# A change to a kernel

A Trainium2 kernel in Tile. Each change is traced through the code before it is run; then its result is given, and at the end why.

## The inputs

From the reference program:

~~~python
D_MODEL = 1024
BATCH = 1
SEQ = 512
DEPTH = 2
EXPAND = 2
D_INNER = EXPAND * D_MODEL
CHUNK = 128
NORM_EPS = 1e-6
S5_WIDTH = D_INNER // 2
S5_GROUP = 16
S5_GROUPS = S5_WIDTH // S5_GROUP
S5_STATE = 64
SSD_WIDTH = D_INNER - S5_WIDTH
SSD_HEAD_DIM = 64
SSD_HEADS = SSD_WIDTH // SSD_HEAD_DIM
SSD_GROUPS = 2
SSD_REP = SSD_HEADS // SSD_GROUPS
SSD_STATE = 128
SSD_CONV = 4
SSD_CONV_DIM = SSD_WIDTH + 2 * SSD_GROUPS * SSD_STATE
AB_PROJ = D_INNER + S5_WIDTH + SSD_CONV_DIM + SSD_HEADS
RET_HEADS = 4
RET_QK_DIM = D_MODEL // RET_HEADS
RET_V_DIM = D_INNER // RET_HEADS
RET_PROJ = 2 * RET_HEADS * RET_QK_DIM + 2 * D_INNER
ROPE_BASE = 10000.0
N_EVEN = (DEPTH + 1) // 2
N_ODD = DEPTH // 2
kernel_name = 's5_ssd_retention_hybrid'
F32 = jnp.float32
_first_inputs = setup_inputs
_narrow_inputs = setup_inputs
~~~

The reference program's inputs, by name, type and shape:

~~~text
x: float32 [1, 512, 1024]
layer_norm_w: float32 [2, 1024]
ab_w_in: float32 [1, 1024, 4624]
s5_lam_re: float32 [1, 64, 64]
s5_lam_im: float32 [1, 64, 64]
s5_log_dt: float32 [1, 64]
s5_b_re: float32 [1, 64, 64, 16]
s5_b_im: float32 [1, 64, 64, 16]
s5_c_re: float32 [1, 64, 16, 64]
s5_c_im: float32 [1, 64, 16, 64]
s5_d: float32 [1, 1024]
s5_glu_w: float32 [1, 1024, 1024]
s5_glu_b: float32 [1, 1024]
ssd_conv_w: float32 [1, 4, 1536]
ssd_conv_b: float32 [1, 1536]
ssd_dt_bias: float32 [1, 16]
ssd_a_log: float32 [1, 16]
ssd_d: float32 [1, 16]
ssd_norm_w: float32 [1, 1024]
ab_w_out: float32 [1, 2048, 1024]
ret_w_in: float32 [1, 1024, 6144]
ret_gn_w: float32 [1, 2048]
ret_gn_b: float32 [1, 2048]
ret_w_out: float32 [1, 2048, 1024]
final_norm_w: float32 [1024]
~~~

## The kernel

This version passes the check below. Parts that the changes do not touch are left out, as marked.

~~~python
# ... lines 1 to 5 stand in the diff
from concourse import mybir
from concourse.masks import make_identity
from concourse._compat import with_exitstack
F32 = mybir.dt.float32
F32R = mybir.dt.float32r
I32 = mybir.dt.int32
AF = mybir.ActivationFunctionType
ALU = mybir.AluOpType
P = 128
SEQ = 512
D = 1024
KD = D // P
EPS = 1e-6
# ... lines 19 to 24 stand in the diff
LN2_LO = -2.12194440e-4
TWO_PI_1 = 6.28125
TWO_PI_2 = 0.0019350051879882812
TWO_PI_3 = 2.0 * math.pi - 6.28125 - 0.0019350051879882812
@with_exitstack
def trunk_kernel(ctx: ExitStack, tc: tile.TileContext, a: dict, out: bass.AP, dbg=None):
    nc = tc.nc
# ... lines 32 to 38 stand in the diff
    def acc(name):
        return pp.tile([P, 512], F32, name=name, tag="acc", bufs=4)
    def aux(name):
        return pp.tile([P, 512], F32, name=name, tag="aux", bufs=4)
    def dump(key, ap):
        if dbg is not None and key in dbg:
            sp.dma_start(dbg[key], ap)
    def const(name, shape, src=None):
        t = cp.tile(shape, F32, name=name)
# ... lines 48 to 54 stand in the diff
        lo = wp.tile([P, KD, P], F32R, name=name + "l", tag="wl", bufs=2)
        act.activation(h, raw, AF.Copy)
        vec.tensor_tensor(lo, raw, h.bitcast(F32), op=ALU.subtract)
        return h, lo
    def mm3(ps, w, xh, xl, ks=range(KD), start=True, stop=True):
        wh, wl = w
        ks = list(ks)
        for i, k in enumerate(ks):
            pe.matmul(ps, wh[:, k, :], xh[k], start=start and i == 0, stop=False)
            pe.matmul(ps, wh[:, k, :], xl[k], start=False, stop=False)
            pe.matmul(ps, wl[:, k, :], xh[k], start=False, stop=stop and i == len(ks) - 1)
# ... lines 66 to 72 stand in the diff
    vec.memset(ones, 1.0)
    def rsqrt_small(y, ss, n, name):
        ms = sm.tile([P, 4], F32, name=name + "ms", tag="rs_ms", bufs=2)
        vec.tensor_scalar(ms, ss, 1.0 / n, EPS, op0=ALU.mult, op1=ALU.add)
        yi = sm.tile([P, 4], I32, name=name + "yi", tag="rs_yi", bufs=2)
        vec.tensor_scalar(yi, ms.bitcast(I32), 1, None, op0=ALU.logical_shift_right)
        vec.tensor_scalar(yi, yi, -1.0, 1597463007.0, op0=ALU.mult, op1=ALU.add)
        cur = yi.bitcast(F32)
        for it in range(3):
            t = sm.tile([P, 4], F32, name=f"{name}t{it}", tag="rs_t", bufs=2)
# ... lines 83 to 86 left out
    def rstd(sqs, n, name, tmp, bc):
        ps = aux(name + "ps")
        for c in range(NC4):
            for i, s in enumerate(sqs):
                pe.matmul(ps[:, c:c + 1], s[:, c * P:(c + 1) * P], ones[:, 0:1],
                          start=i == 0, stop=i == len(sqs) - 1)
        y = sm.tile([P, 4], F32, name=name + "y", tag="rs_y", bufs=4)
        rsqrt_small(y, ps[:, 0:4], n, name)
        if bc is None:
            return y
        vec.tensor_tensor(tmp.rearrange("p (c l) -> p c l", c=NC4),
                          ident.unsqueeze(1).broadcast_to([P, NC4, P]),
                          y.unsqueeze(2).broadcast_to([P, NC4, P]), op=ALU.mult)
        pb = aux(name + "pb")
        pe.matmul(pb, ones, tmp, start=True, stop=True)
        act.activation(bc, pb, AF.Copy)
        return y
    def t(name, dt=F32):
# ... lines 105 to 143 stand in the diff
        v = sv.tile(sA, F32, name="dt_v")
        vec.tensor_tensor(v, ps_v[:, 0:64].rearrange("p (c h) -> p c h", c=NC4),
                          hpar[:, 0, :].unsqueeze(1).broadcast_to(sA), op=ALU.add)
        e = sv.tile(sA, F32, name="dt_e")
        vec.scalar_tensor_tensor(e, v, -1.0, v, op0=ALU.mult, op1=ALU.max)
        act.activation(e, e, AF.Exp, scale=-1.0)
        ea = sv.tile([P, 16], F32, name="ea")
        act.activation(ea, hpar[:, 1, :], AF.Exp)
        s_ = sv.tile(sA, F32, name="dt_s")
        vec.tensor_scalar(s_, e, 2.0, None, op0=ALU.add)
        vec.reciprocal(s_, s_)
        vec.tensor_tensor(s_, s_, e, op=ALU.mult)
        z = sv.tile(sA, F32, name="dt_z")
        vec.tensor_tensor(z, s_, s_, op=ALU.mult)
        q = sv.tile(sA, F32, name="dt_q")
        vec.tensor_scalar(q, z, 1.0 / 15, None, op0=ALU.mult)
        for n in (13, 11, 9, 7, 5, 3):
            vec.scalar_tensor_tensor(q, q, 1.0 / n, z, op0=ALU.add, op1=ALU.mult)
        vec.scalar_tensor_tensor(q, q, 1.0, s_, op0=ALU.add, op1=ALU.mult)
        vec.tensor_scalar(v, v, 0.0, None, op0=ALU.max)
        dtn = sv.tile(sA, F32, name="dtn")
        vec.scalar_tensor_tensor(dtn, q, 2.0, v, op0=ALU.mult, op1=ALU.add)
        da = sv.tile(sA, F32, name="da")
# ... lines 167 to 174 stand in the diff
        aT = t("aT")[0:16].rearrange("p (c l) -> p c l", c=NC4)
# ... lines 176 to 201 stand in the diff
            cs = slice(c * P, (c + 1) * P)
            ps_cb = aux(f"cb{c}")
            for gr in range(2):
                pe.matmul(ps_cb[:, gr * P:(gr + 1) * P], bT[gr][:, cs], cT[gr][:, cs], start=True, stop=True)
# ... lines 206 to 218 stand in the diff
                    pe.transpose(ps_b[:, gr * P:(gr + 1) * P], bT[gr][:, cs], ident)
                bn = sv.tile([P, 2, P], F32, name=f"bn{c}", tag="bn", bufs=2)
# ... lines 221 to 244 stand in the diff
                    nprev = t(f"prev{c}{gr}")
                    if c == 0:
                        act.activation(nprev, ps_s, AF.Copy)
                    else:
                        vec.tensor_tensor(nprev.rearrange("p (h d) -> p h d", d=64),
                                          prev[gr].rearrange("p (h d) -> p h d", d=64),
                                          cd.unsqueeze(2).broadcast_to([P, 8, 64]), op=ALU.mult)
                        vec.tensor_tensor(nprev, nprev, ps_s, op=ALU.add)
                if c > 0:
                    act.activation(abc, abc, AF.Exp)
                    pool.tensor_tensor(abc, abc, cT[gr][:, cs].unsqueeze(1).broadcast_to([P, 8, P]), op=ALU.mult)
                ps_y = aux(f"y{c}{gr}")
                for pr in range(4):
# ... lines 258 to 264 stand in the diff
                    m = 4 * gr + pr
                    vec.scalar_tensor_tensor(yb[m][:, cs], xbc[m][:, cs], chp[:, 0, m:m + 1],
# ... lines 267 to 299 stand in the diff
                m = 4 * gr + i
                vec.scalar_tensor_tensor(yb[m], yb[m], chp[:, 1, m:m + 1], rg, op0=ALU.mult, op1=ALU.mult)
                h, lo = t(f"ybh{m}", F32R), t(f"ybl{m}", F32R)
# ... lines 303 to 344 stand in the diff
        t1, t2 = conj_tmp
        eng.tensor_tensor(t1, xr, yr, op=ALU.mult)
        eng.tensor_tensor(t2, xi, yi, op=ALU.mult)
        eng.tensor_tensor(orr, t1, t2, op=ALU.subtract)
        eng.tensor_tensor(t1, xr, yi, op=ALU.mult)
        eng.tensor_tensor(t2, xi, yr, op=ALU.mult)
        eng.tensor_tensor(oi, t1, t2, op=ALU.add)
    def s5_params(lctx, sv, cp, fp):
        W = 64
        cnt = [0]
        def s(name=None, w=W):
            cnt[0] += 1
            return sv.tile([P, w], F32, name=f"s5s{cnt[0]}", tag="s5s", bufs=14)
        pr = sv.tile([P, 3, W], F32, name="s5p")
        sp.dma_start(pr, a["s5p"])
        def exp_parts(x):
# ... lines 361 to 364 left out
            vec.tensor_scalar(n, n, MAGIC, None, op0=ALU.subtract)
# ... lines 366 to 379 left out
        vec.tensor_tensor(dt, em, sf, op=ALU.add)
# ... lines 381 to 384 left out
        vec.tensor_tensor(xa, lr, dt, op=ALU.mult)
        sf, em = exp_parts(xa)
        mag = s()
        vec.tensor_tensor(mag, em, sf, op=ALU.add)
        em1 = s()
        vec.scalar_tensor_tensor(em1, sf, -1.0, em, op0=ALU.add, op1=ALU.add)
        th = s()
        vec.tensor_tensor(th, li, dt, op=ALU.mult)
        n = s()
        vec.tensor_scalar(n, th, 0.5 / math.pi, MAGIC, op0=ALU.mult, op1=ALU.add)
        vec.tensor_scalar(n, n, MAGIC, None, op0=ALU.subtract)
# ... lines 396 to 402 left out
        vec.tensor_tensor(zz, hh, hh, op=ALU.mult)
        qq = sv.tile([P, 2 * W], F32, name="s5qq")
        vec.tensor_scalar(qq, zz, 1.0 / math.factorial(13), None, op0=ALU.mult)
        for k in (11, 9, 7, 5, 3):
            sg = 1.0 if (k // 2) % 2 == 0 else -1.0
            vec.scalar_tensor_tensor(qq, qq, sg / math.factorial(k), zz, op0=ALU.add, op1=ALU.mult)
        vec.scalar_tensor_tensor(qq, qq, 1.0, hh, op0=ALU.add, op1=ALU.mult)
        sh, ch = qq[:, 0:W], qq[:, W:]
# ... lines 411 to 414 left out
        vec.scalar_tensor_tensor(st, sh, 2.0, ch, op0=ALU.mult, op1=ALU.mult)
        vec.tensor_tensor(pw[:, 1, 1, :], st, mag, op=ALU.mult)
        vec.scalar_tensor_tensor(nr, sh, -2.0, sh, op0=ALU.mult, op1=ALU.mult)
        vec.tensor_tensor(nr, nr, mag, op=ALU.mult)
        vec.tensor_tensor(nr, nr, em1, op=ALU.add)
        vec.tensor_scalar(pw[:, 1, 0, :], nr, 1.0, None, op0=ALU.add)
        den, t1, t2 = s(), s(), s()
        vec.tensor_tensor(den, lr, lr, op=ALU.mult)
        vec.tensor_tensor(t1, li, li, op=ALU.mult)
        vec.tensor_tensor(den, den, t1, op=ALU.add)
        vec.reciprocal(den, den)
        cf = sv.tile([P, 2, W], F32, name="s5cf")
        ai = pw[:, 1, 1, :]
        vec.tensor_tensor(t1, nr, lr, op=ALU.mult)
        vec.tensor_tensor(t2, ai, li, op=ALU.mult)
        vec.tensor_tensor(t1, t1, t2, op=ALU.add)
        vec.tensor_tensor(cf[:, 0, :], t1, den, op=ALU.mult)
        vec.tensor_tensor(t1, ai, lr, op=ALU.mult)
        vec.tensor_tensor(t2, nr, li, op=ALU.mult)
        vec.tensor_tensor(t1, t1, t2, op=ALU.subtract)
# ... lines 435 to 437 left out
        for lo_, n_ in ((1, 1), (2, 2), (4, 4)):
            base = pw[:, lo_, :, :]
            sh_ = [P, n_, W]
            cmul(vec, (pw[:, lo_ + 1:lo_ + 1 + n_, 0, :], pw[:, lo_ + 1:lo_ + 1 + n_, 1, :]),
                 (pw[:, 1:1 + n_, 0, :], pw[:, 1:1 + n_, 1, :]),
                 (base[:, 0, :].unsqueeze(1).broadcast_to(sh_), base[:, 1, :].unsqueeze(1).broadcast_to(sh_)),
                 sh_, "pw", (cm1[:, 0:n_, :], cm2[:, 0:n_, :]))
        al = f0(fp, "s5al", [P, 8, 2, 32])
        sb = [P, 8, 32]
        cmul(vec, (al[:, :, 0, :], al[:, :, 1, :]),
             (pw[:, 1:9, 0, 32:64], pw[:, 1:9, 1, 32:64]),
             (cf[:, 0, 32:64].unsqueeze(1).broadcast_to(sb), cf[:, 1, 32:64].unsqueeze(1).broadcast_to(sb)),
             sb, "al", (cm1[:, :, 0:32], cm2[:, :, 0:32]))
        al_d = dp.tile([8, 2, P, 32], F32, name="al_d")
        sp.dma_start(al_d.rearrange("k c q f -> q (k c) f"), al.rearrange("p k c f -> p (k c) f"))
        a8 = sv.tile([P, 2, 2, 32], F32, name="s5a8")
# ... lines 454 to 457 left out
        dump("pw", pw), dump("cf", cf)
        return dict(pw=pw, al_d=al_d, cf=cf, a8=a8)
    def f0(fp, name, shape):
        return fp.tile(shape, F32, name=name, tag="f")
    def s5_early(s5, f):
        kd = dp.tile([4, P, 2, 256], F32, name="kd")
        zt = f("s5z", [P, 2, P])
        pool.memset(zt, 0.0)
# ... lines 466 to 472 stand in the diff
        for j in range(4):
            U = f(f"U{j}", [P, 16, NK])
            for tt in range(T5):
                sp.dma_start(U[16 * tt:16 * tt + 16],
                             u_d[tt, 256 * j:256 * j + 256, :].rearrange("(g c) k -> c g k", c=16))
            Us.append(U)
            alt, bt = [], []
            for c in range(2):
                al = f(f"al{j}{c}", [P, 2, 16, 32])
                for tt in range(T5):
                    src = s5["al_d"][T5 - 1 - tt, c, :, :].rearrange("(h g) f -> h g f", h=2)[:, 16 * j:16 * j + 16, :]
                    sp.dma_start(al[16 * tt:16 * tt + 16].rearrange("p h g f -> p h (g f)"),
                                 src.rearrange("h g f -> h (g f)").partition_broadcast(16))
                b = f(f"b{j}{c}", [P, 2, 16, 32])
                sp.dma_start(b, a["s5bP"][j, c])
                alt.append(al), bt.append(b)
            pss = [aux(f"S{j}{c}") for c in range(2)]
            for par in range(2):
                gs = slice(8 * par, 8 * par + 8)
                Pt = f(f"P{j}{par}", [P, 8, 2, 2, 32])
                for c, (i0, i1, op) in enumerate((((0, 0), (1, 1), ALU.subtract), ((0, 1), (1, 0), ALU.add))):
                    tm = f(f"tm{j}{par}{c}", [P, 2, 2, 8, 32])
                    eng = pool if c else vec
                    eng.tensor_tensor(tm[:, 0], alt[i0[0]][:, :, gs, :], bt[i0[1]][:, :, gs, :], op=ALU.mult)
                    eng.tensor_tensor(tm[:, 1], alt[i1[0]][:, :, gs, :], bt[i1[1]][:, :, gs, :], op=ALU.mult)
                    eng.tensor_tensor(Pt[:, :, c, :, :].rearrange("p g h f -> p h g f"), tm[:, 0], tm[:, 1], op=op)
                for i in range(8):
                    for c in range(2):
                        pe.matmul(pss[c][64 * par:64 * par + 64, i * NK:(i + 1) * NK],
                                  Pt[:, i, c].rearrange("p h f -> p (h f)"), U[:, 8 * par + i, :],
                                  start=True, stop=True)
# ... lines 504 to 509 stand in the diff
            m2 = sv.tile([P, 2, 32], F32, name=f"sn{k}", tag="sm2", bufs=2)
            vec.tensor_tensor(m2[:, 0], a8[:, 1, 0], X[:, 1, :, k], op=ALU.mult)
            vec.tensor_tensor(m2[:, 1], a8[:, 1, 1], X[:, 0, :, k], op=ALU.mult)
# ... lines 513 to 588 stand in the diff
                sp.dma_start(u.rearrange("p (t k) -> p t k", t=T5),
                             u_d[:, (2 * j + par) * P:(2 * j + par + 1) * P, :].rearrange("t c k -> c t k"))
                uj.append(u.rearrange("p (t k) -> p t k", t=T5))
            yp = [t(f"yp{j}{par}") for par in range(2)]
# ... lines 593 to 599 stand in the diff
                        uj[par][:, 4 * th:4 * th + 4, :], chp[:, 2, 2 * j + par:2 * j + par + 1],
                        ps_t.rearrange("p (t r k) -> p t r k", t=4, r=2)[:, :, par, :], op0=ALU.mult, op1=ALU.add)
            for par in range(2):
                y = t(f"y5{j}{par}")
                act.activation(y.rearrange("p (k t) -> p t k", t=T5),
                               yp[par].rearrange("p (t k) -> p t k", t=T5), AF.Gelu_apprx_tanh)
# ... lines 606 to 616 stand in the diff
        dect = []
        for h in range(4):
            d = tt_(f"dect{h}")
            sp.dma_start(d, a["dect"][h])
            dect.append(d)
        hh, hl, sq = [], [], []
# ... lines 623 to 635 stand in the diff
        vec.tensor_copy(rnat, y_)
        vec.tensor_tensor(cosT, cosT, rbc, op=ALU.mult)
        vec.tensor_tensor(sinT, sinT, rbc, op=ALU.mult)
        def proj(src, name):
            ps = acc(name)
            mm3(ps, ld_w(src, name), hh, hl)
            return ps
        def rot(h, which):
            pe_, po_ = (proj(a["w_qk"][h, which, i], f"qk{h}{which}{i}") for i in range(2))
            r = []
            for i, (x0, x1, op) in enumerate(((pe_, po_, ALU.subtract), (po_, pe_, ALU.add))):
                t1, t2 = tt_(f"rt{h}{which}{i}"), tt_(f"ru{h}{which}{i}")
                vec.tensor_tensor(t1, x0, cosT, op=ALU.mult)
                vec.tensor_tensor(t2, x1, sinT, op=ALU.mult)
                pool.tensor_tensor(t1, t1, t2, op=op)
                r.append(t1)
            return r
        def qkv(h):
            q = rot(h, 0)
# ... lines 655 to 666 stand in the diff
                        kk = 2 * qd + i
                        pe.matmul(ps[c], hh[kk][:, cs], wh[:, i, :], start=kk == 0, stop=False)
                        pe.matmul(ps[c], hh[kk][:, cs], wl[:, i, :], start=False, stop=False)
                        pe.matmul(ps[c], hl[kk][:, cs], wh[:, i, :], start=False, stop=kk == KD - 1)
            v = []
            for c in range(NC4):
                x = tt_(f"v{h}{c}s")
                mu = sm.tile([P, 1], F32, name=f"mu{h}{c}", tag="mu", bufs=4)
                act.activation(x, ps[c], AF.Identity, scale=rnat[:, c:c + 1], accum_out=mu)
                vec.tensor_scalar(mu, mu, -1.0 / 512, None, op0=ALU.mult)
                vec.tensor_scalar(x, x, mu, None, op0=ALU.add)
                v.append(x)
            sc = []
            for s in range(NC4):
                n = SEQ - s * P
                x = tt_(f"sc{h}{s}")
                pss = aux(f"sc{h}{s}p")
# ... lines 684 to 686 left out
                sc.append(x)
            o, sqs = [], []
            for vt in range(4):
                pso = aux(f"o{h}{vt}p")
# ... lines 691 to 696 left out
                act.activation(sx, x, AF.Square)
                if vt:
                    pool.tensor_tensor(sqs[0], sqs[0], sx, op=ALU.add)
                o.append(x), sqs.append(sx)
            ro, dgo = tt_(f"ro{h}"), tt_(f"dgo{h}")
            rstd(sqs[:1], 512, f"rso{h}", dgo, ro)
# ... lines 703 to 706 left out
        def gate(h, o):
            yh, yl = [], []
            for vt in range(4):
                m = 4 * h + vt
                ps = proj(a["w_g"][m], f"g{m}")
                g = tt_(f"g{m}s")
                vec.tensor_tensor(g, ps, rbc, op=ALU.mult)
                act.activation(g, g, AF.Silu)
                vec.scalar_tensor_tensor(g, o[vt], gnp[:, 1, m:m + 1], g, op0=ALU.add, op1=ALU.mult)
                th, tl = t(f"yh{m}", F32R), t(f"yl{m}", F32R)
                split(g, th, tl)
                yh.append(th), yl.append(tl)
            return yh, yl
        def outp(hf, yh, yl, done):
# ... lines 721 to 727 stand in the diff
        g0 = gate(0, o0)
        o2 = qkv(2)
        g1 = gate(1, o1)
        o3 = qkv(3)
        outp(0, g0[0] + g1[0], g0[1] + g1[1], lambda m: None)
        g2 = gate(2, o2)
        g3 = gate(3, o3)
        fin = [[tt_(f"fin{c}{i}") for i in range(2)] for c in range(NC4)]
        sqf = []
        def done(m):
            s = tt_(f"fs{m}")
            act.activation(s, hT[m], AF.Square)
            if m:
                pool.tensor_tensor(sqf[0], sqf[0], s, op=ALU.add)
            sqf.append(s)
            pst = aux(f"ft{m}")
            for c in range(NC4):
# ... lines 745 to 751 stand in the diff
            for i in range(2):
                (vec.tensor_scalar(fin[c][i], fin[c][i], rf[:, c:c + 1], None, op0=ALU.mult) if i else
                 act.activation(fin[c][i], fin[c][i], AF.Identity, scale=rf[:, c:c + 1]))
                sp.dma_start(out[c * P:(c + 1) * P, i * 512:(i + 1) * 512], fin[c][i])
    with ExitStack() as l0:
        layer0(l0)
    with ExitStack() as l1:
# ... lines 759 to 762 left out
def _layout(i):
    x = np.asarray
    r = {}
    r["xT"] = x(i["x"])[0].T.reshape(KD, P, SEQ)
    r["lnw"] = x(i["layer_norm_w"]).reshape(2, KD, P).transpose(2, 0, 1)
    w = x(i["ab_w_in"])[0]
    r["w_za"] = _tiles(w[:, 0:1024], KD, 8)
    r["w_zb"] = _tiles(w[:, 1024:2048], KD, 8)
    r["w_u"] = _tiles(w[:, 2048:3072], KD, 8)
    r["w_xbc"] = _tiles(w[:, 3072:4608], KD, 12)
    wd = np.zeros((D, P), np.float32)
    wd[:, 0:16] = w[:, 4608:4624]
    r["w_dt"] = _tiles(wd, KD, 1)[0]
    cw = x(i["ssd_conv_w"])[0].reshape(4, 12, P).transpose(2, 1, 0)
    cb = x(i["ssd_conv_b"])[0].reshape(12, P).T[:, :, None]
# ... lines 778 to 782 left out
    par = np.stack([x(i["s5_lam_re"])[0], x(i["s5_lam_im"])[0],
                    np.broadcast_to(x(i["s5_log_dt"])[0][:, None], (64, 64))])
    pa = par.reshape(3, 4, 2, 8, 64).transpose(2, 4, 0, 1, 3).reshape(P, 3, 32)
    pb = par.reshape(3, 64, 2, 32).transpose(2, 1, 0, 3).reshape(P, 3, 32)
# ... lines 787 to 804 left out
    th = (np.arange(SEQ, dtype=np.float32)[None, :] * ang[:, None]).astype(np.float64)
# ... lines 806 to 826 left out
~~~

## The check

Each version is built for the chip and then run in the instruction-level simulator with its race detector on. The run must end, and the outputs must be finite and agree with the reference within bounds. A version can fail by a data race, a semaphore race, a deadlock, NaN or inf, wrong values, a read of memory that it has not written, or a refusal by the build. The simulator fills memory that was never written with NaN and refuses most reads of bytes that still belong to an earlier tile. Tile gives a tile its slot at its first write; tiles of one tag take their slots in the order in which the code first writes them, while other ready work may be reordered; a deadlock over slots is found when the kernel is built.

## Change 1, to the kernel above

~~~diff
--- before.py
+++ after.py
@@ -1,5 +1,5 @@
 import math
-from contextlib import ExitStack
+from contextlib import ExitStack, contextmanager
 import numpy as np
 import concourse.bass as bass
 import concourse.tile as tile
@@ -19,6 +19,7 @@
 NC4 = SEQ // P
 T5 = 8
 NK = SEQ // T5
+TB, FB, QB = 43, 11, 40
 MAGIC = 12582912.0
 LOG2E = 1.4426950408889634
 LN2_HI = 0.693359375
@@ -32,7 +33,7 @@
     vec, act, pool, pe, sp = nc.vector, nc.scalar, nc.gpsimd, nc.tensor, nc.sync
     cp = ctx.enter_context(tc.tile_pool(name="cp", bufs=1))
     wp = ctx.enter_context(tc.tile_pool(name="wp", bufs=2))
-    tp = ctx.enter_context(tc.tile_pool(name="tp", bufs=40))
+    tp = ctx.enter_context(tc.tile_pool(name="tp", bufs=TB))
     sm = ctx.enter_context(tc.tile_pool(name="sm", bufs=1))
     pp = ctx.enter_context(tc.tile_pool(name="pp", bufs=4, space=bass.MemoryType.PSUM))
     dp = ctx.enter_context(tc.tile_pool(name="dp", bufs=1, space=bass.MemoryType.DRAM))
@@ -48,7 +49,22 @@
         if src is not None:
             sp.dma_start(t, src)
         return t
+    wcount = [0]
+    @contextmanager
+    def rank(v):
+        old = tc.cur_priority
+        tc.cur_priority = v
+        yield
+        tc.cur_priority = old
+    def rank_w():
+        wcount[0] += 1
+        return rank(-2000000 + 20 * wcount[0])
+    def rank_e():
+        return rank(-1000000 + 20 * wcount[0])
     def ld_w(src, name):
+        with rank_w():
+            return ld_w_(src, name)
+    def ld_w_(src, name):
         raw = wp.tile([P, KD, P], F32, name=name + "w", tag="raw", bufs=3)
         sp.dma_start(raw, src)
         h = wp.tile([P, KD, P], F32R, name=name + "h", tag="wh", bufs=2)
@@ -66,7 +82,7 @@
     def split(src, th, tl):
         act.activation(th, src, AF.Copy)
         vec.tensor_tensor(tl, src, th.bitcast(F32), op=ALU.subtract)
-    lnw = const("lnw", [P, 2, KD], a["lnw"])
+    lnw = const("lnw", [P, 2, KD])
     ident = cp.tile([P, P], F32, name="ident")
     make_identity(nc, ident)
     ones = cp.tile([P, P], F32, name="ones")
@@ -105,39 +121,62 @@
         return tp.tile([P, SEQ], dt, name=name, tag="t")
     hT = []
     def layer0(lctx):
-        fp = lctx.enter_context(tc.tile_pool(name="fp", bufs=12))
+        fp = lctx.enter_context(tc.tile_pool(name="fp", bufs=FB))
         cv = lctx.enter_context(tc.tile_pool(name="cv", bufs=2))
         xp = lctx.enter_context(tc.tile_pool(name="xp", bufs=1))
         sv = lctx.enter_context(tc.tile_pool(name="sv", bufs=1))
         def f(name, shape, dt=F32):
             return fp.tile(shape, dt, name=name, tag="f")
         xh, xl, sq = [], [], []
-        for k in range(KD):
-            x = t(f"x{k}")
-            sp.dma_start(x, a["xT"][k])
-            w = lnw[:, 0, k:k + 1]
-            h, lo, s = t(f"xh{k}", F32R), t(f"xl{k}", F32R), t(f"xs{k}")
-            act.activation(h, x, AF.Identity, scale=w)
-            vec.scalar_tensor_tensor(lo, x, w, h.bitcast(F32), op0=ALU.mult, op1=ALU.subtract)
-            act.activation(s, x, AF.Square)
-            xh.append(h), xl.append(lo), sq.append(s)
         def proj(src, name):
             ps = acc(name)
             mm3(ps, ld_w(src, name), xh, xl)
             return ps
+        w0 = ld_w(a["w_u"][0], "u0")
+        xs = []
+        with rank(-1500000):
+            for k in range(KD):
+                x = t(f"x{k}")
+                sp.dma_start(x, a["xT"][k])
+                xs.append(x)
+            sp.dma_start(lnw, a["lnw"])
+            for k in range(KD):
+                w = lnw[:, 0, k:k + 1]
+                h, lo = t(f"xh{k}", F32R), t(f"xl{k}", F32R)
+                act.activation(h, xs[k], AF.Identity, scale=w)
+                vec.scalar_tensor_tensor(lo, xs[k], w, h.bitcast(F32), op0=ALU.mult, op1=ALU.subtract)
+                xh.append(h), xl.append(lo)
+        for k in range(KD):
+            act.activation(xs[k], xs[k], AF.Square)
+            if k:
+                pool.tensor_tensor(xs[0], xs[0], xs[k], op=ALU.add)
+        rbc = cp.tile([P, SEQ], F32, name="rbc0")
+        dg = t("dg0")
+        rstd(xs[:1], D, "rs0", dg, rbc)
         tri = const("tri", [P, P], a["tri"])
         cvw = const("cvw", [P, 12, 5], a["cvw"])
         hpar = const("hpar", [P, 2, 16], a["hpar"])
         chp = const("chp", [P, 4, KD], a["chp"])
+        u_d = dp.tile([T5, D, NK], F32, name="u_d")
+        for m in range(8):
+            if m:
+                ps = proj(a["w_u"][m], f"u{m}")
+            else:
+                ps = acc("u0")
+                mm3(ps, w0, xh, xl)
+            with rank_e():
+                us = t(f"us{m}")
+                vec.tensor_tensor(us.rearrange("p (t k) -> p t k", t=T5),
+                                  ps.rearrange("p (k t) -> p t k", t=T5),
+                                  rbc.rearrange("p (k t) -> p t k", t=T5), op=ALU.mult)
+                sp.dma_start(u_d[:, m * P:(m + 1) * P, :].rearrange("t c k -> c t k"),
+                             us.rearrange("p (t k) -> p t k", t=T5))
+        s5 = s5_params(lctx, sv, cp, fp)
         ps_dt = proj(a["w_dt"], "dt")
-        rbc = cp.tile([P, SEQ], F32, name="rbc0")
-        dg = t("dg0")
-        for c in range(1, KD):
-            pool.tensor_tensor(sq[0], sq[0], sq[c], op=ALU.add)
-        rstd(sq[:1], D, "rs0", dg, rbc)
         sA = [P, NC4, 16]
         vT = t("vT")[0:16]
-        vec.tensor_tensor(vT, ps_dt[0:16], rbc[0:16], op=ALU.mult)
+        with rank_e():
+            vec.tensor_tensor(vT, ps_dt[0:16], rbc[0:16], op=ALU.mult)
         ps_v = aux("ps_v")
         for c in range(NC4):
             pe.transpose(ps_v[:, c * 16:(c + 1) * 16], vT[:, c * P:(c + 1) * P], ident[0:16, 0:16])
@@ -167,8 +206,8 @@
         vec.scalar_tensor_tensor(da, dtn, -1.0, ea.unsqueeze(1).broadcast_to(sA), op0=ALU.mult, op1=ALU.mult)
         ps_a = aux("ps_a")
         pe.matmul(ps_a[:, 0:64], tri, da.rearrange("p c h -> p (c h)"), start=True, stop=True)
-        acs = sv.tile(sA, F32, name="acs")
-        vec.tensor_copy(acs.rearrange("p c h -> p (c h)"), ps_a[:, 0:64])
+        nacs = sv.tile(sA, F32, name="nacs")
+        vec.tensor_scalar(nacs.rearrange("p c h -> p (c h)"), ps_a[:, 0:64], -1.0, None, op0=ALU.mult)
         ps_at = aux("ps_at")
         for c in range(NC4):
             pe.matmul(ps_at[0:16, c * P:(c + 1) * P], da[:, c, :], tri, start=True, stop=True)
@@ -176,26 +215,34 @@
         vec.tensor_copy(aT.rearrange("p c l -> p (c l)"), ps_at[0:16])
         at_d = dp.tile([NC4, 16, P], F32, name="at_d")
         sp.dma_start(at_d.rearrange("c h l -> h c l"), aT)
-        dump("acs", acs), dump("dtn", dtn)
-        xsb = xp.tile([P, KD, SEQ], F32, name="xsb", tag="big")
+        dump("dtn", dtn)
+        s5_early(s5, f)
+        X, U = s5_state(s5, f, xp, sv, u_d)
         xbc = []
         for m in range(12):
             ps = proj(a["w_xbc"][m], f"xbc{m}")
-            pad = cv.tile([P, SEQ + 3], F32, name=f"pad{m}", tag="pad")
-            pool.memset(pad[:, 0:3], 0.0)
-            vec.tensor_tensor(pad[:, 3:], ps, rbc, op=ALU.mult)
-            g = xsb[:, m, :] if m < 8 else t(f"cva{m}")
+            with rank_e():
+                pad = cv.tile([P, SEQ + 3], F32, name=f"pad{m}", tag="pad")
+                pool.memset(pad[:, 0:3], 0.0)
+                vec.tensor_tensor(pad[:, 3:], ps, rbc, op=ALU.mult)
+            g = t(f"cva{m}")
             act.activation(g, pad[:, 0:SEQ], AF.Identity, scale=cvw[:, m, 0:1], bias=cvw[:, m, 4:5])
             for j in range(1, 4):
                 vec.scalar_tensor_tensor(g, pad[:, j:j + SEQ], cvw[:, m, j:j + 1], g,
                                          op0=ALU.mult, op1=ALU.add)
             act.activation(g, g, AF.Silu)
             xbc.append(g)
-            if m == 2:
-                s5 = s5_params(lctx, sv, cp, fp)
         dump("xs0", xbc[0]), dump("xs11", xbc[11])
         bT, cT = xbc[8:10], xbc[10:12]
-        s5_early(s5, f)
+        s5_scan(s5, X, sv)
+        z_d = dp.tile([16, P, SEQ], F32, name="z_d")
+        for w, o in ((a["w_zb"], 0), (a["w_za"], 8)):
+            for m in range(8):
+                ps = proj(w[m], f"z{o + m}")
+                with rank_e():
+                    zt = t(f"z{o + m}s")
+                    vec.tensor_tensor(zt, ps, rbc, op=ALU.mult)
+                    sp.dma_start(z_d[o + m], zt)
         yb = [t(f"yb{m}") for m in range(8)]
         prev = [None, None]
         for c in range(NC4):
@@ -206,13 +253,6 @@
             cbm = sv.tile([P, 2, P], F32, name=f"cbm{c}", tag="cbm", bufs=2)
             vec.tensor_tensor(cbm, ps_cb[:, 0:256].rearrange("p (g l) -> p g l", g=2),
                               tri.unsqueeze(1).broadcast_to([P, 2, P]), op=ALU.mult)
-            xdt = f(f"xdt{c}", [P, 16, 64])
-            for hf in range(2):
-                ps_x = aux(f"px{c}{hf}")
-                for i in range(4):
-                    pe.transpose(ps_x[:, i * P:(i + 1) * P], xbc[4 * hf + i][:, cs], ident)
-                vec.tensor_tensor(xdt[:, 8 * hf:8 * hf + 8, :], ps_x.rearrange("p (h d) -> p h d", d=64),
-                                  dtn[:, c, 8 * hf:8 * hf + 8].unsqueeze(2).broadcast_to([P, 8, 64]), op=ALU.mult)
             if c < NC4 - 1:
                 ps_b = aux(f"pb{c}")
                 for gr in range(2):
@@ -221,24 +261,29 @@
                 act.activation(bn.rearrange("p g l -> p (g l)"), ps_b[:, 0:256], AF.Copy)
             for gr in range(2):
                 hs = slice(8 * gr, 8 * gr + 8)
+                xdt = t(f"xdt{c}{gr}").rearrange("p (h d) -> p h d", d=64)
+                ps_x = aux(f"px{c}{gr}")
+                for i in range(4):
+                    pe.transpose(ps_x[:, i * P:(i + 1) * P], xbc[4 * gr + i][:, cs], ident)
+                vec.tensor_tensor(xdt, ps_x.rearrange("p (h d) -> p h d", d=64),
+                                  dtn[:, c, hs].unsqueeze(2).broadcast_to([P, 8, 64]), op=ALU.mult)
                 abc = f(f"abc{c}{gr}", [P, 8, P])
                 sp.dma_start(abc, at_d[c, hs, :].partition_broadcast(P))
                 dec = f(f"dec{c}{gr}", [P, 8, P])
                 for i in range(8):
-                    vec.tensor_scalar(dec[:, i, :], abc[:, i, :], acs[:, c, 8 * gr + i:8 * gr + i + 1], 0.0,
-                                      op0=ALU.subtract, op1=ALU.min)
-                act.activation(dec, dec, AF.Exp)
-                vec.tensor_tensor(dec, dec, cbm[:, gr, :].unsqueeze(1).broadcast_to([P, 8, P]), op=ALU.mult)
+                    act.activation(dec[:, i, :], abc[:, i, :], AF.Exp, bias=nacs[:, c, 8 * gr + i:8 * gr + i + 1])
+                vec.scalar_tensor_tensor(dec, dec, 1.0, cbm[:, gr, :].unsqueeze(1).broadcast_to([P, 8, P]),
+                                         op0=ALU.min, op1=ALU.mult)
                 nprev = None
                 if c < NC4 - 1:
                     ds = sv.tile([P, 8], F32, name=f"ds{c}{gr}", tag="ds", bufs=2)
                     cd = sv.tile([P, 8], F32, name=f"cd{c}{gr}", tag="cd", bufs=2)
-                    vec.tensor_tensor(ds, abc[:, :, P - 1], acs[:, c, hs], op=ALU.subtract)
+                    vec.tensor_tensor(ds, abc[:, :, P - 1], nacs[:, c, hs], op=ALU.add)
                     act.activation(ds, ds, AF.Exp)
                     if c > 0:
                         act.activation(cd, abc[:, :, P - 1], AF.Exp)
                     xds = t(f"xds{c}{gr}")
-                    pool.tensor_tensor(xds.rearrange("p (h d) -> p h d", d=64), xdt[:, hs, :],
+                    pool.tensor_tensor(xds.rearrange("p (h d) -> p h d", d=64), xdt,
                                        ds.unsqueeze(2).broadcast_to([P, 8, 64]), op=ALU.mult)
                     ps_s = aux(f"st{c}{gr}")
                     pe.matmul(ps_s, bn[:, gr, :], xds, start=True, stop=True)
@@ -258,7 +303,7 @@
                     for hh in range(2):
                         i = 2 * pr + hh
                         o = ps_y[64 * hh:64 * hh + 64, pr * P:(pr + 1) * P]
-                        pe.matmul(o, xdt[:, 8 * gr + i, :], dec[:, i, :], start=True, stop=c == 0)
+                        pe.matmul(o, xdt[:, i, :], dec[:, i, :], start=True, stop=c == 0)
                         if c > 0:
                             pe.matmul(o, prev[gr][:, 64 * i:64 * i + 64], abc[:, i, :], start=False, stop=True)
                 for pr in range(4):
@@ -267,33 +312,19 @@
                                              ps_y[:, pr * P:(pr + 1) * P], op0=ALU.mult, op1=ALU.add)
                 prev[gr] = nprev
         dump("yb0", yb[0]), dump("yb5", yb[5])
-        u_d = dp.tile([T5, D, NK], F32, name="u_d")
-        for m in range(8):
-            ps = proj(a["w_u"][m], f"u{m}")
-            us = t(f"us{m}")
-            vec.tensor_tensor(us.rearrange("p (t k) -> p t k", t=T5),
-                              ps.rearrange("p (k t) -> p t k", t=T5),
-                              rbc.rearrange("p (k t) -> p t k", t=T5), op=ALU.mult)
-            sp.dma_start(u_d[:, m * P:(m + 1) * P, :].rearrange("t c k -> c t k"),
-                         us.rearrange("p (t k) -> p t k", t=T5))
-        X, U = s5_scan(s5, f, xp, sv, u_d)
-        for gr in range(2):
-            for i in range(4):
-                m = 4 * gr + i
-                ps = proj(a["w_zb"][m], f"zb{m}")
-                zt = t(f"zb{m}s")
-                vec.tensor_tensor(zt, ps, rbc, op=ALU.mult)
-                act.activation(zt, zt, AF.Silu)
-                pool.tensor_tensor(yb[m], yb[m], zt, op=ALU.mult)
         ybh, ybl = [], []
         for gr in range(2):
             sqs = []
             for i in range(4):
-                s = t(f"ybs{gr}{i}")
-                act.activation(s, yb[4 * gr + i], AF.Square)
+                m = 4 * gr + i
+                zt = t(f"zb{m}r")
+                sp.dma_start(zt, z_d[m])
+                act.activation(zt, zt, AF.Silu)
+                pool.tensor_tensor(yb[m], yb[m], zt, op=ALU.mult)
+                act.activation(zt, yb[m], AF.Square)
                 if i:
-                    pool.tensor_tensor(sqs[0], sqs[0], s, op=ALU.add)
-                sqs.append(s)
+                    pool.tensor_tensor(sqs[0], sqs[0], zt, op=ALU.add)
+                sqs.append(zt)
             rg, dgg = t(f"rg{gr}"), t(f"dgg{gr}")
             rstd(sqs[:1], 512, f"rsg{gr}", dgg, rg)
             for i in range(4):
@@ -303,42 +334,43 @@
                 split(yb[m], h, lo)
                 ybh.append(h), ybl.append(lo)
         dump("ybn0", yb[0])
+        y5 = s5_out(s5, f, t, sv, u_d, X, U, chp)
+        dump("y50", y5[0]), dump("y55", y5[5])
         for m in range(KD):
             ps = acc(f"ob{m}")
             mm3(ps, ld_w(a["w_o0"][m, 1], f"ob{m}"), ybh, ybl)
-            x = t(f"xr{m}")
-            sp.dma_start(x, a["xT"][m])
-            vec.tensor_tensor(x, ps, x, op=ALU.add)
-            hT.append(x)
-        za = []
-        for m in range(8):
-            ps = proj(a["w_za"][m], f"za{m}")
-            zt = t(f"za{m}s")
-            vec.tensor_tensor(zt, ps, rbc, op=ALU.mult)
-            act.activation(zt, zt, AF.Silu)
-            za.append(zt)
-        y5 = s5_out(s5, f, t, sv, u_d, X, U, chp)
-        dump("y50", y5[0]), dump("y55", y5[5])
-        y5h, y5l = [], []
+            with rank_e():
+                x = t(f"xr{m}")
+                sp.dma_start(x, a["xT"][m])
+                vec.tensor_tensor(x, ps, x, op=ALU.add)
+                hT.append(x)
+        y5h, y5l, za = [], [], []
         for m in range(8):
             h, lo = t(f"y5h{m}", F32R), t(f"y5l{m}", F32R)
             split(y5[m], h, lo)
             y5h.append(h), y5l.append(lo)
+        for m in range(8):
+            zt = t(f"za{m}r")
+            sp.dma_start(zt, z_d[8 + m])
+            act.activation(zt, zt, AF.Silu)
+            pool.tensor_tensor(zt, zt, y5[m], op=ALU.mult)
+            za.append(zt)
         yah, yal = [], []
         for m in range(8):
             ps = acc(f"gl{m}")
             mm3(ps, ld_w(a["w_glu"][m], f"gl{m}"), y5h, y5l)
-            sg = t(f"sg{m}")
-            act.activation(sg, ps, AF.Sigmoid, bias=chp[:, 3, m:m + 1])
-            pool.tensor_tensor(za[m], za[m], y5[m], op=ALU.mult)
-            vec.tensor_tensor(sg, sg, za[m], op=ALU.mult)
-            h, lo = t(f"yah{m}", F32R), t(f"yal{m}", F32R)
-            split(sg, h, lo)
+            with rank_e():
+                sg = t(f"sg{m}")
+                act.activation(sg, ps, AF.Sigmoid, bias=chp[:, 3, m:m + 1])
+                vec.tensor_tensor(sg, sg, za[m], op=ALU.mult)
+                h, lo = t(f"yah{m}", F32R), t(f"yal{m}", F32R)
+                split(sg, h, lo)
             yah.append(h), yal.append(lo)
         for m in range(KD):
             ps = acc(f"oa{m}")
             mm3(ps, ld_w(a["w_o0"][m, 0], f"oa{m}"), yah, yal)
-            vec.tensor_tensor(hT[m], hT[m], ps, op=ALU.add)
+            with rank_e():
+                vec.tensor_tensor(hT[m], hT[m], ps, op=ALU.add)
             dump(f"h{m}", hT[m])
     def cmul(eng, o, x, y, shape, name, conj_tmp):
         (orr, oi), (xr, xi), (yr, yi) = o, x, y
@@ -466,7 +498,7 @@
         for j in range(4):
             sp.dma_start(kd[j, :, :, 0:P], zt)
         s5["kd"] = kd
-    def s5_scan(s5, f, xp, sv, u_d):
+    def s5_state(s5, f, xp, sv, u_d):
         X = xp.tile([P, 2, 32, NK], F32, name="X", tag="big")
         pool.memset(X[:, :, :, 0:1], 0.0)
         Us = []
@@ -504,6 +536,8 @@
             for c in range(2):
                 act.activation(X[:, c, 8 * j:8 * j + 8, 1:NK],
                                pss[c].rearrange("p (g k) -> p g k", k=NK)[:, :, 0:NK - 1], AF.Copy)
+        return X, Us
+    def s5_scan(s5, X, sv):
         a8 = s5["a8"]
         for k in range(1, NK - 1):
             m1 = sv.tile([P, 2, 32], F32, name=f"sm{k}", tag="sm1", bufs=2)
@@ -513,76 +547,86 @@
             vec.tensor_tensor(m1, a8[:, 0], X[:, :, :, k], op=ALU.mult)
             vec.tensor_tensor(m2, m2, X[:, :, :, k + 1], op=ALU.add)
             vec.tensor_tensor(X[:, :, :, k + 1], m1, m2, op=ALU.add)
-        dump("X", X)
-        return X, Us
     def s5_out(s5, f, t, sv, u_d, X, Us, chp):
         pw, kd, cf = s5["pw"], s5["kd"], s5["cf"]
-        sA = [P, 32, 16]
-        bA, ct = f("s5bA", [P, 2, 32, 16]), f("s5c", [P, 2, 32, 16])
-        sp.dma_start(bA, a["s5bA"])
-        sp.dma_start(ct, a["s5c"])
-        c0 = cf[:, 0, 0:32].unsqueeze(2).broadcast_to(sA)
-        c1 = cf[:, 1, 0:32].unsqueeze(2).broadcast_to(sA)
-        cm = f("s5cm", [P, 2, 32, 16])
-        bd = []
-        for ci, (x0, x1, op) in enumerate(((bA[:, 0], bA[:, 1], ALU.subtract), (bA[:, 1], bA[:, 0], ALU.add))):
-            d = f(f"s5bd{ci}", [P, 32, 32])
-            pool.memset(d, 0.0)
-            vec.tensor_tensor(cm[:, 0], c0, x0, op=ALU.mult)
-            vec.tensor_tensor(cm[:, 1], c1, x1, op=ALU.mult)
-            for par in range(2):
-                q = slice(64 * par, 64 * par + 64)
-                vec.tensor_tensor(d[q, :, 16 * par:16 * par + 16], cm[q, 0], cm[q, 1], op=op)
-            bd.append(d)
+        sH = [P, 16, 16]
+        bAh, ct, nct, bd = [], [], [], []
+        for ci in range(2):
+            x, y = t(f"s5bA{ci}"), t(f"s5ct{ci}")
+            x, y = (q.rearrange("p (g c) -> p g c", c=16) for q in (x, y))
+            sp.dma_start(x, a["s5bA"][:, ci])
+            sp.dma_start(y, a["s5c"][:, ci])
+            bAh.append(x), ct.append(y)
         nct = t("nct").rearrange("p (g c) -> p g c", c=16)
-        vec.tensor_scalar(nct, ct[:, 0], -1.0, None, op0=ALU.mult)
+        vec.tensor_scalar(nct, ct[0], -1.0, None, op0=ALU.mult)
+        cm = t("s5cm").rearrange("p (i g c) -> p i g c", i=2, c=16)
+        for gh in range(2):
+            gl = slice(16 * gh, 16 * gh + 16)
+            c0 = cf[:, 0, gl].unsqueeze(2).broadcast_to(sH)
+            c1 = cf[:, 1, gl].unsqueeze(2).broadcast_to(sH)
+            for ci, op in enumerate((ALU.subtract, ALU.add)):
+                d = t(f"s5bd{gh}{ci}").rearrange("p (g c) -> p g c", c=32)
+                pool.memset(d, 0.0)
+                vec.tensor_tensor(cm[:, 0], c0, bAh[ci][:, gl], op=ALU.mult)
+                vec.tensor_tensor(cm[:, 1], c1, bAh[1 - ci][:, gl], op=ALU.mult)
+                for par in range(2):
+                    q = slice(64 * par, 64 * par + 64)
+                    vec.tensor_tensor(d[q, :, 16 * par:16 * par + 16], cm[q, 0], cm[q, 1], op=op)
+                bd.append(d)
         y5 = []
         for j in range(4):
             O = []
             ps_k = aux(f"K{j}")
-            for hf in range(2):
-                gs = slice(8 * j + 4 * hf, 8 * j + 4 * hf + 4)
-                o = f(f"O{j}{hf}", [P, 4, 2, T5, 16])
-                tm = f(f"ot{j}{hf}", [P, 2, 4, T5 * 16])
-                sh = [P, 4, T5, 16]
+            for qt in range(4):
+                gs = slice(8 * j + 2 * qt, 8 * j + 2 * qt + 2)
+                o = t(f"O{j}{qt}").rearrange("p (g c l) -> p g c l", g=2, c=2)
+                sh = [P, 2, T5, 16]
                 def cb(x):
                     return x.unsqueeze(2).broadcast_to(sh)
                 def pb(c):
                     return pw[:, 0:T5, c, gs].rearrange("p k g -> p g k").unsqueeze(3).broadcast_to(sh)
-                for c, (x0, x1, p0, p1) in enumerate(((ct[:, 0, gs], ct[:, 1, gs], 0, 1),
-                                                      (nct[:, gs], ct[:, 1, gs], 1, 0))):
+                for c, (x0, x1, p0, p1) in enumerate(((ct[0][:, gs], ct[1][:, gs], 0, 1),
+                                                      (nct[:, gs], ct[1][:, gs], 1, 0))):
+                    tm = t(f"ot{j}{qt}{c}").rearrange("p (i g l) -> p i g l", i=2, g=2)
+                    eng = pool if c else vec
                     tv = [tm[:, i].rearrange("p g (k c) -> p g k c", c=16) for i in range(2)]
-                    for gg in range(4):
-                        pool.tensor_tensor(tv[0][:, gg], cb(x0)[:, gg], pb(p0)[:, gg], op=ALU.mult)
-                        pool.tensor_tensor(tv[1][:, gg], cb(x1)[:, gg], pb(p1)[:, gg], op=ALU.mult)
-                    pool.tensor_tensor(o[:, :, c].rearrange("p g k c -> p g (k c)"), tm[:, 0], tm[:, 1], op=ALU.subtract)
+                    eng.tensor_tensor(tv[0], cb(x0), pb(p0), op=ALU.mult)
+                    eng.tensor_tensor(tv[1], cb(x1), pb(p1), op=ALU.mult)
+                    eng.tensor_tensor(o[:, :, c], tm[:, 0], tm[:, 1], op=ALU.subtract)
                 O.append(o)
-                for q in range(4):
+                for i in range(2):
+                    q, hf = 2 * (qt % 2) + i, qt // 2
+                    gp = 8 * j + 4 * hf + q
                     for c in range(2):
-                        pe.matmul(ps_k[32 * q:32 * q + 32, hf * P:(hf + 1) * P], bd[c][:, 8 * j + 4 * hf + q, :],
-                                  o[:, q, c].rearrange("p k c -> p (k c)"), start=c == 0, stop=c == 1)
+                        pe.matmul(ps_k[32 * q:32 * q + 32, hf * P:(hf + 1) * P], bd[2 * (gp // 16) + c][:, gp % 16, :],
+                                  o[:, i, c], start=c == 0, stop=c == 1)
             ks = sv.tile([P, 2, P], F32, name=f"ks{j}", tag="ks", bufs=2)
             act.activation(ks.rearrange("p g l -> p (g l)"), ps_k[:, 0:256], AF.Copy)
             sp.dma_start(kd[j, :, :, P:], ks)
-            Tp = [f(f"T{j}{hf}", [P, 8, P]) for hf in range(2)]
-            for hf in range(2):
+            Tp = []
+            for qt in range(4):
+                x = t(f"T{j}{qt}").rearrange("p (q l) -> p q l", l=P)
+                hf, q0 = qt // 2, 64 * (qt % 2)
                 for tt in range(T5):
-                    src = kd[j, :, hf, P - 16 * tt:2 * P - 16 * tt].rearrange("(q c) l -> c q l", c=16)
-                    sp.dma_start(Tp[hf][16 * tt:16 * tt + 16], src)
-            ysb = f(f"ysb{j}", [P, T5, 8, 16])
+                    src = kd[j, q0:q0 + 64, hf, P - 16 * tt:2 * P - 16 * tt].rearrange("(q c) l -> c q l", c=16)
+                    sp.dma_start(x[16 * tt:16 * tt + 16], src)
+                Tp.append(x)
+            ysb = [t(f"ysb{j}{th}").rearrange("p (t i c) -> p t i c", t=4, c=16) for th in range(2)]
             for hf in range(2):
                 ps_y = aux(f"Y{j}{hf}")
                 for i in range(4):
                     gp = 8 * j + 4 * hf + i
+                    qt = 2 * hf + i // 2
                     for par in range(2):
                         q = slice(64 * par, 64 * par + 64)
                         dst = ps_y[q, i * P:(i + 1) * P]
-                        pe.matmul(dst, Us[j][:, 8 * par + 4 * hf + i, :], Tp[hf][:, 2 * i + par, :], start=True, stop=False)
                         for c in range(2):
-                            pe.matmul(dst, X[q, c, gp, :], O[hf][q, i, c].rearrange("p k c -> p (k c)"),
-                                      start=False, stop=c == 1)
-                act.activation(ysb[:, :, 4 * hf:4 * hf + 4, :],
-                               ps_y.rearrange("p (i t c) -> p t i c", i=4, t=T5), AF.Copy)
+                            pe.matmul(dst, X[q, c, gp, :], O[qt][q, i % 2, c], start=c == 0, stop=False)
+                        pe.matmul(dst, Us[j][:, 8 * par + 4 * hf + i, :], Tp[qt][:, 2 * (i % 2) + par, :],
+                                  start=False, stop=True)
+                for th in range(2):
+                    act.activation(ysb[th][:, :, 4 * hf:4 * hf + 4, :],
+                                   ps_y.rearrange("p (i t c) -> p t i c", i=4, t=T5)[:, 4 * th:4 * th + 4], AF.Copy)
             uj = []
             for par in range(2):
                 u = t(f"ur{j}{par}")
@@ -593,7 +637,7 @@
             for th in range(2):
                 ps_t = aux(f"Yt{j}{th}")
                 for i in range(4):
-                    pe.transpose(ps_t[:, i * P:(i + 1) * P], ysb[:, 4 * th + i].rearrange("p i c -> p (i c)"), ident)
+                    pe.transpose(ps_t[:, i * P:(i + 1) * P], ysb[th][:, i].rearrange("p i c -> p (i c)"), ident)
                 for par in range(2):
                     vec.scalar_tensor_tensor(
                         yp[par].rearrange("p (t k) -> p t k", t=T5)[:, 4 * th:4 * th + 4, :],
@@ -606,11 +650,13 @@
                 y5.append(y)
         return y5
     def layer1(lctx):
-        tq = lctx.enter_context(tc.tile_pool(name="tq", bufs=40))
+        tq = lctx.enter_context(tc.tile_pool(name="tq", bufs=QB))
         def tt_(name, dt=F32):
             return tq.tile([P, SEQ], dt, name=name, tag="t2")
         gnp = const("gnp", [P, 2, 16], a["gnp"])
-        fnw = const("fnw", [P, D], a["fnw"])
+        fnw = [tt_(f"fnw{i}") for i in range(2)]
+        for i in range(2):
+            sp.dma_start(fnw[i], a["fnw"][:, i * 512:(i + 1) * 512])
         cosT, sinT = tt_(f"cosT"), tt_(f"sinT")
         sp.dma_start(cosT, a["cosT"])
         sp.dma_start(sinT, a["sinT"])
@@ -623,13 +669,14 @@
         for k in range(KD):
             w = lnw[:, 1, k:k + 1]
             h, lo, s = t(f"hh{k}", F32R), t(f"hl{k}", F32R), t(f"hs{k}")
-            act.activation(h, hT[k], AF.Identity, scale=w)
-            vec.scalar_tensor_tensor(lo, hT[k], w, h.bitcast(F32), op0=ALU.mult, op1=ALU.subtract)
+            with rank_e():
+                act.activation(h, hT[k], AF.Identity, scale=w)
+                vec.scalar_tensor_tensor(lo, hT[k], w, h.bitcast(F32), op0=ALU.mult, op1=ALU.subtract)
             act.activation(s, hT[k], AF.Square)
             if k:
                 pool.tensor_tensor(sq[0], sq[0], s, op=ALU.add)
             hh.append(h), hl.append(lo), sq.append(s)
-        rbc = cp.tile([P, SEQ], F32, name="rbc1")
+        rbc = tt_("rbc1")
         dg = tt_(f"dg1")
         rnat = cp.tile([P, 4], F32, name="rnat")
         y_ = rstd(sq[:1], D, "rs1", dg, rbc)
@@ -655,12 +702,8 @@
             k = rot(h, 1)
             ps = [acc(f"v{h}{c}") for c in range(NC4)]
             for qd in range(4):
-                raw = wp.tile([P, 2, 512], F32, name=f"v{h}{qd}w", tag="raw", bufs=3)
-                sp.dma_start(raw, a["w_v"][h, qd])
-                wh = wp.tile([P, 2, 512], F32R, name=f"v{h}{qd}h", tag="wh", bufs=2)
-                wl = wp.tile([P, 2, 512], F32R, name=f"v{h}{qd}l", tag="wl", bufs=2)
-                act.activation(wh, raw, AF.Copy)
-                vec.tensor_tensor(wl, raw, wh.bitcast(F32), op=ALU.subtract)
+                wh, wl = (q.rearrange("p k m -> p (k m)").rearrange("p (i n) -> p i n", n=512)
+                          for q in ld_w(a["w_v"][h, qd].rearrange("p i (j m) -> p (i j) m", m=P), f"v{h}{qd}"))
                 for c in range(NC4):
                     cs = slice(c * P, (c + 1) * P)
                     for i in range(2):
@@ -721,7 +764,8 @@
             for m in range(KD):
                 ps = acc(f"out{hf}{m}")
                 mm3(ps, ld_w(a["w_o1"][m, hf], f"out{hf}{m}"), yh, yl)
-                vec.tensor_tensor(hT[m], hT[m], ps, op=ALU.add)
+                with rank_e():
+                    vec.tensor_tensor(hT[m], hT[m], ps, op=ALU.add)
                 done(m)
         o0 = qkv(0)
         o1 = qkv(1)
@@ -745,7 +789,7 @@
                 pe.transpose(pst[:, c * P:(c + 1) * P], hT[m][:, c * P:(c + 1) * P], ident)
             for c in range(NC4):
                 vec.tensor_tensor(fin[c][m // 4][:, (m % 4) * P:(m % 4 + 1) * P], pst[:, c * P:(c + 1) * P],
-                                  fnw[:, m * P:(m + 1) * P], op=ALU.mult)
+                                  fnw[m // 4][:, (m % 4) * P:(m % 4 + 1) * P], op=ALU.mult)
         outp(1, g2[0] + g3[0], g2[1] + g3[1], done)
         rf = rstd(sqf[:1], D, "rsf", None, None)
         for c in range(NC4):
~~~

### Trace

1. Hunks in order.
- Imports and constants: `contextmanager`, `TB, FB, QB = 43, 11, 40`. Pool tp goes 40 to 43, fp goes 12 to 11.
- `rank`, `rank_w`, `rank_e` set `tc.cur_priority`; `ld_w` wraps `ld_w_`.
- `lnw` loses its load here; layer0 loads it.
- layer0 head: `xs` tiles, in-place squares, `rstd` early, the `u` projections, then `s5_params`.
- `acs` becomes `nacs` (negated); `xsb` goes, so `xbc` takes 12 "t" tiles; `s5_scan` splits into `s5_state` and `s5_scan`; z goes through DRAM `z_d`.
- SSD: `xdt` per group in "t"; Exp before the min.
- Gates reload z; `s5_out` precedes the ob projections and moves from "f" to "t" tiles in quarters.
- layer1: `fnw` and `rbc` move to "t2"; v weights go through `ld_w`; priorities change.

2. Does `return` inside `with rank_w():` leave the priority changed? The generator resumes after `yield` on a normal return and runs `tc.cur_priority = old`. Priority moves only ready work; data edges remain Tile's.

3. `lnw` has no source at its creation. Its first reader is `act.activation(h, xs[k], AF.Identity, scale=w)`, and `sp.dma_start(lnw, a["lnw"])` stands above it in the code. The read is ordered after the write.

4. Squares overwrite `xs[k]`. Both `h` and `lo` read it earlier in the code, so the overwrite carries a write-after-read edge. `xs[0]` is squared at k=0, summed for k=1..7, then read by `rstd`. `rbc` is written there before `us0` reads it; u0 to u3 can fill the four "acc" banks, but `rstd` uses "aux" and needs none of them.

5. "f" slots, 11 of 4 KiB. In `s5_state` at j=0: U0, al, b, al, b, P, tm, tm = 8. At j=3: U0..U3 (4), al and b (4), P (1), two tm = 11. P31 then waits for a slot that P30's matmuls or the earlier tm free, and neither depends on P31. In SSD four U stay and 7 slots rotate for abc and dec. `s5_out` takes no "f" tile. No cycle.

6. "t" slots, 43. In SSD: xbc 12, yb 8, prev 2, nprev 2, xdt, xds = 26, plus at most 16 of xh/xl = 42, and those 16 die with the z projections, which need nothing later. In `s5_out`, ybh/ybl hold 16 because ob comes afterwards. At j=3: 16 + bd 4 + ct 2 + nct 1 + six y5 = 29; O 4 gives 33; T 4 gives 37; ysb 2 gives 39; ur 2 gives 41; yp 2 gives 43. The ot tiles are dead before T must fill the last slots, and O and T die at the Y matmuls, so y5 finds room.

7. The glu loop: hT 8, y5h/y5l 16, za 8-m, yah/yal 2m. At `sg` of m=0 this is 33; m=3, 36; m=7, 24+1+14+1 = 40. After `za[7]` is consumed, h and lo make 41. y5 is gone by then through the za multiplies. It fits 43. In layer1: hT 8, hh/hl 16, g0 and g1 with 16 = 40.

8. "t2", 40 slots: fnw 2, cos and sin 2, dect 4, rbc 1 = 9 lasting. `qkv(1)` adds o0 4, q 2, k 2, v 4, sc 4, o 4, squares 2, ro and dgo 2 = 33. Lines 691 to 696 and 703 to 706 are left out; only a few transients could stand there. A late gate adds at most a few more, and gate 0 depends on nothing in `qkv(2)`.

9. Space: tp grows 3 × 2 KiB = 6 KiB; cp loses fnw 4 KiB and rbc1 2 KiB. In layer0 fp loses another 4 KiB and "big" stays at 16 KiB (X is 2·32·64·4 bytes). No growth.

10. SSD decay. Before, the code computed exp(min(abc − acs, 0)); now `AF.Exp, bias=nacs[...]` and then min with 1.0 and times cbm. Exp is monotone, so min(exp(d), 1) equals exp(min(d, 0)). For l < s, d is positive and can be large: acs is a sum of up to 128 terms dt·A, so d above 88 would overflow fp32 to inf in `dec`. The next operation takes min(inf, 1) = 1 and multiplies by cbm, which `tri` made 0. No NaN arises: inf never meets 0 directly. Whether an inf in an intermediate counts depends on the input ranges, which are not printed, and on the check's strictness. This stays open as a risk. `ds` uses `+ nacs` with the same sign meaning as before.

11. `s5_out` indices. gp = 8j + 4hf + q, with hf = qt//2 and q = 2(qt%2)+i, equals 8j + 2qt + i, matching `gs`. `bd[2 * (gp // 16) + c][:, gp % 16]`: for j=1, qt=3, i=1, gp=15, uses bd[c] row 15; for j=2, qt=0, gp=16, uses bd[2+c] row 0. The append order, gh outer and ci inner, agrees. The sources of `bAh[1 - ci]` reproduce the old pairs.

12. T quarters: the old block index 2i+par lies in 0..7; the new `q0` takes four 16-partition blocks, and `2 * (i % 2) + par` in `Tp[2 * hf + i // 2]` selects the same one. `ysb[th]` carries t = 4th..4th+3 from the sliced view, and `ysb[th][:, i]` is one 128-wide row.

13. The Y groups now run X, X, U with start on X c=0. The Trainium skill's PSUM page says `first_mm` clears the whole bank for the written quadrants. Each (i, par) group ends before the next starts in those quadrants, so earlier columns are never added to again. par 0 and par 1 write partitions 0-63 and 64-127. Could two row tiles collide? The pars' quadrants differ.

14. Operands: `pb` has free dims g, k and a zero step, and `tv`, `cb` match [2, 8, 16]; three free dims fit. GpSimd gets only SBUF tiles. `nacs` reads PSUM on VectorE, a single PSUM input. The sliced vec writes at partitions 64 take both inputs from 64, the same start quadrant.

15. DRAM trips: `z_d[o + m]` is written for zb at 0..7 and za at 8..15; reads use `z_d[m]` and `z_d[8 + m]`. `u_d` is written before `s5_state`. `s5_early` allocates `kd` and zeroes its left half before T is read; the right half comes from `ks` per j.

16. v weights: [P, 2, 512] viewed as (i j) m is the same contiguous 1024 elements, and the inverse view yields wh[:, i, :] of 512. `fnw[m // 4][:, (m % 4) * P...]` matches the old column m·P.

17. Weighing: slots, indices, DRAM order and accumulation all close. The riskiest new access is the unclamped Exp into `dec`; the line closing it for the outputs is `op0=ALU.min, op1=ALU.mult` against the masked cbm. Should an intermediate inf count, the failure would be E; slot deadlock through the unseen lines comes next. The forecast is a pass.

Verdict before the run: it passes the check (chance of passing: 77 in 100).

### Result

The version produced NaN or inf.

~~~text
NonfiniteError: dt.float32@abc00_2512_set:[[1024, 128], [1, 128]]_acted has 3278 nonfinite elements, 20.00732421875%
~~~

## Trying a fix

Step 10 found this fault. The [1, 128] pattern of `abc00` is one head of chunk 0, group 0, and its activated result holds 3278 non-finite elements of 16384, 20.007 per cent. The difference has to be capped at zero before `AF.Exp`.

~~~diff
--- before.py
+++ after.py
@@ -272,5 +272,7 @@
                 dec = f(f"dec{c}{gr}", [P, 8, P])
                 for i in range(8):
-                    act.activation(dec[:, i, :], abc[:, i, :], AF.Exp, bias=nacs[:, c, 8 * gr + i:8 * gr + i + 1])
+                    vec.tensor_scalar(dec[:, i, :], abc[:, i, :], nacs[:, c, 8 * gr + i:8 * gr + i + 1], 0.0,
+                                      op0=ALU.add, op1=ALU.min)
+                act.activation(dec, dec, AF.Exp)
                 vec.scalar_tensor_tensor(dec, dec, 1.0, cbm[:, gr, :].unsqueeze(1).broadcast_to([P, 8, P]),
                                          op0=ALU.min, op1=ALU.mult)
~~~

With `ALU.add` of `nacs` and `ALU.min` with 0.0, every argument of the Exp is at most zero, so its result cannot overflow. The other Exp calls on `abc` and `ds` take arguments of at most about zero, because the sums only fall along the chunk. No tile is added and no slot count moves. What remains is a second fault hidden behind this early stop, in `s5_out` or layer1, whose indices closed in the trace; a pass is the likelier outcome. Chance of passing: 82 in 100.

The patched version passed the check.

The run confirms the clamp in front of `AF.Exp`: no later fault showed, though the patched version was not run on a chip and no other hunk was tested alone. The patch cures the overflow. It gives up the subtraction folded into the activation's `bias`, so eight VectorE instructions per chunk and group return, followed by one Exp over the whole of `dec` as before the change; the kept `min` with 1.0 is now a spare bound. The other printed Exp calls of the SSD loop need no clamp.

## Why change 1 failed

The rule is the check's "NaN or inf", and the failing run shows that it is applied to the result of a single instruction, even where later code would remove the value. Before the change, `op0=ALU.subtract, op1=ALU.min` with 0.0 ahead of Exp protected these lines.

By the code's arithmetic, min(inf, 1) is 1 and the masked `cbm` entry is 0, so a chip's output should be unharmed; only the checker objects. A chip was not run.

The trace in hindsight. Step 10 found the line and the overflow, and then let it go: "Whether an inf in an intermediate counts depends on the input ranges, which are not printed, and on the check's strictness." The printed check asks for finite outputs but also lists "NaN or inf" among the failures without confining it to them, so the strict reading was the safer one. The size of the decay was open too, and the removed clamp was a sign that it mattered. Step 17 named the case ("Should an intermediate inf count") but leaned on "the line closing it for the outputs" and ranked a pass first.

Step 10's move from exp(min(d, 0)) to min(exp(d), 1) is right for the final values, which is why they would not have shown the fault.

Step 17's slot deadlock was only a risk. Such a deadlock is found at build, and the failing version had already reached the simulator; the patched version keeps the pool sizes and passed.

To carry over. When a change moves a clamp from before an Exp to after it, compute the largest argument the Exp now sees, masked positions included: if that argument overflows the Exp, a check that refuses inf on the way fails the version even if a later min and a zero mask make the output right.
